# Prologue staging of the PEER key tables through DRAM, their first load into the arena, and ScalarE's evacuation order in the first step

A Trainium2 kernel in raw Bass, reviewed for correctness before it was run.

## The reference

~~~python
import math
import jax
import jax.numpy as jnp
from jax import lax
import numpy as np
D_MODEL = 1024
BATCH = 1
SEQ = 512
DEPTH = 2
MIX_WIDTH = D_MODEL
GDN_HEADS = 4
GDN_DK = D_MODEL // 8
GDN_DV = D_MODEL // 8
GDN_CONV = 4
GDN_CHUNK = 64
GDN_QK = GDN_HEADS * GDN_DK
GDN_V = GDN_HEADS * GDN_DV
SC_WIDTH = D_MODEL // 4
SC_CONV = 3
DIFF_HEADS = 4
DIFF_DV = D_MODEL // 16
DIFF_DQK = DIFF_DV // 2
DIFF_QK = DIFF_HEADS * 2 * DIFF_DQK
DIFF_V = DIFF_HEADS * DIFF_DV
ATTN_BLOCK = 128
REL_BUCKETS = 32
REL_MAX_DIST = 128
PEER_HEADS = 8
PEER_KEYS = 128
PEER_EXPERTS = PEER_KEYS * PEER_KEYS
PEER_TOPK = 16
PEER_DKEY = D_MODEL // 4
PEER_BLOCK = 128
EPS = 1e-6
IN_SPLITS = (GDN_QK, GDN_QK, GDN_V, GDN_V, GDN_HEADS, GDN_HEADS,
             SC_WIDTH, SC_WIDTH, SC_WIDTH,
             DIFF_QK, DIFF_QK, DIFF_V)
IN_WIDTH = 2 * GDN_QK + 2 * GDN_V + 2 * GDN_HEADS + 3 * SC_WIDTH + 2 * DIFF_QK + DIFF_V
kernel_name = 'hybrid_gdn_shortconv_diffattn_peer'
def rms_norm(x, gain):
    xf = x.astype(jnp.float32)
    y = xf * lax.rsqrt(jnp.mean(xf * xf, axis=-1, keepdims=True) + EPS)
    return (y * gain.astype(jnp.float32)).astype(x.dtype)
def l2_norm(x):
    xf = x.astype(jnp.float32)
    return (xf * lax.rsqrt(jnp.sum(xf * xf, axis=-1, keepdims=True) + EPS)).astype(x.dtype)
def causal_depthwise_conv(x, w):
    width, ch = w.shape
    return lax.conv_general_dilated(
        x, w[:, None, :].astype(x.dtype), window_strides=(1,), padding=[(width - 1, 0)],
        dimension_numbers=('NWC', 'WIO', 'NWC'), feature_group_count=ch)
def gated_delta_rule(q, k, v, g, beta):
    b, s, h, dk = q.shape
    dv = v.shape[-1]
    nc = s // GDN_CHUNK
    f32 = jnp.float32
    def chunks(t):
        t = t.reshape((b, nc, GDN_CHUNK, h) + t.shape[3:])
        return jnp.moveaxis(t, (1, 3), (0, 2))
    qc = chunks(q.astype(f32) * (dk ** -0.5))
    kc = chunks(k.astype(f32))
    vc = chunks(v.astype(f32))
    gc = jnp.cumsum(chunks(g.astype(f32)), axis=-1)
    bc = chunks(beta.astype(f32))
    idx = jnp.arange(GDN_CHUNK)
    tril = idx[:, None] >= idx[None, :]
    strict = idx[:, None] > idx[None, :]
    decay = jnp.exp(jnp.where(tril, gc[..., :, None] - gc[..., None, :], -jnp.inf))
    kb = kc * bc[..., None]
    vb = vc * bc[..., None]
    lower = jnp.where(strict, jnp.einsum('nbhid,nbhjd->nbhij', kb, kc) * decay, 0.0)
    eye = jnp.eye(GDN_CHUNK, dtype=f32)
    tmat = lax.linalg.triangular_solve(eye + lower, jnp.broadcast_to(eye, lower.shape),
                                       left_side=True, lower=True, unit_diagonal=True)
    u = jnp.einsum('nbhij,nbhjd->nbhid', tmat, vb)
    w = jnp.einsum('nbhij,nbhjd->nbhid', tmat, kb * jnp.exp(gc)[..., None])
    qk_intra = jnp.where(tril, jnp.einsum('nbhid,nbhjd->nbhij', qc, kc) * decay, 0.0)
    def step(state, inp):
        q_i, k_i, u_i, w_i, g_i, a_i = inp
        v_new = u_i - jnp.einsum('bhcd,bhde->bhce', w_i, state)
        o = (jnp.einsum('bhcd,bhde->bhce', q_i * jnp.exp(g_i)[..., None], state)
             + jnp.einsum('bhij,bhje->bhie', a_i, v_new))
        g_last = g_i[..., -1]
        state = (state * jnp.exp(g_last)[..., None, None]
                 + jnp.einsum('bhcd,bhce->bhde', k_i * jnp.exp(g_last[..., None] - g_i)[..., None], v_new))
        return state, o
    state0 = jnp.zeros((b, h, dk, dv), f32)
    _, o = lax.scan(step, state0, (qc, kc, u, w, gc, qk_intra))
    return jnp.moveaxis(o, (0, 2), (1, 3)).reshape(b, s, h, dv)
def gdn_mixer(q, k, v, z, b_logit, a_logit, conv_w, a_log, dt_bias, out_norm):
    bsz, s, _ = q.shape
    dt = q.dtype
    qkv = jax.nn.silu(causal_depthwise_conv(jnp.concatenate([q, k, v], axis=-1), conv_w))
    q, k, v = jnp.split(qkv, [GDN_QK, 2 * GDN_QK], axis=-1)
    q = l2_norm(q.reshape(bsz, s, GDN_HEADS, GDN_DK))
    k = l2_norm(k.reshape(bsz, s, GDN_HEADS, GDN_DK))
    v = v.reshape(bsz, s, GDN_HEADS, GDN_DV)
    beta = jax.nn.sigmoid(b_logit.astype(jnp.float32))
    g = -jnp.exp(a_log.astype(jnp.float32)) * jax.nn.softplus(a_logit.astype(jnp.float32) + dt_bias.astype(jnp.float32))
    o = gated_delta_rule(q, k, v, g, beta)
    o = rms_norm(o, out_norm) * jax.nn.silu(z.reshape(bsz, s, GDN_HEADS, GDN_DV).astype(jnp.float32))
    return o.reshape(bsz, s, GDN_V).astype(dt)
def short_conv_mixer(gate_b, gate_c, hx, conv_w):
    return gate_b * causal_depthwise_conv(gate_c * hx, conv_w)
def rel_bucket(rel):
    max_exact = REL_BUCKETS // 2
    n = jnp.maximum(rel, 0)
    large = max_exact + (jnp.log(jnp.maximum(n, max_exact).astype(jnp.float32) / max_exact)
                         / math.log(REL_MAX_DIST / max_exact) * (REL_BUCKETS - max_exact)).astype(jnp.int32)
    large = jnp.minimum(large, REL_BUCKETS - 1)
    return jnp.where(n < max_exact, n, large)
def diff_attention(q, k, v, q_gain, k_gain, lam_params, subln, rel_bias, lambda_init):
    bsz, s, _ = q.shape
    f32 = jnp.float32
    q = rms_norm(q.reshape(bsz, s, DIFF_HEADS, 2, DIFF_DQK), q_gain) * (DIFF_DQK ** -0.5)
    k = rms_norm(k.reshape(bsz, s, DIFF_HEADS, 2, DIFF_DQK), k_gain)
    v = v.reshape(bsz, s, DIFF_HEADS, DIFF_DV)
    lp = lam_params.astype(f32)
    lam = jnp.exp(jnp.sum(lp[0] * lp[1])) - jnp.exp(jnp.sum(lp[2] * lp[3])) + lambda_init
    nqb = s // ATTN_BLOCK
    qb = q.reshape(bsz, nqb, ATTN_BLOCK, DIFF_HEADS, 2, DIFF_DQK).transpose(1, 0, 3, 4, 2, 5)
    kt = k.transpose(0, 2, 3, 1, 4)
    vt = v.transpose(0, 2, 1, 3)
    k_pos = jnp.arange(s)
    def block(args):
        q_blk, i = args
        q_pos = i * ATTN_BLOCK + jnp.arange(ATTN_BLOCK)
        rel = q_pos[:, None] - k_pos[None, :]
        bias = jnp.moveaxis(rel_bias[rel_bucket(rel)], -1, 0).astype(f32)
        logits = jnp.einsum('bhmqd,bhmkd->bhmqk', q_blk, kt).astype(f32) + bias[None, :, None]
        logits = jnp.where(rel >= 0, logits, -jnp.inf)
        p = jax.nn.softmax(logits, axis=-1)
        attn = p[:, :, 0] - lam * p[:, :, 1]
        return jnp.einsum('bhqk,bhkd->bhqd', attn.astype(vt.dtype), vt)
    o = lax.map(block, (qb, jnp.arange(nqb)))
    o = o.transpose(1, 0, 3, 2, 4).reshape(bsz, s, DIFF_HEADS, DIFF_DV)
    o = rms_norm(o, subln) * (1.0 - lambda_init)
    return o.reshape(bsz, s, DIFF_V)
def peer_ffn(x, w_q, sub_keys, u_tab, v_tab):
    bsz, s, d = x.shape
    t = bsz * s
    xf = x.reshape(t, d)
    q = (xf @ w_q).reshape(t, PEER_HEADS, 2, PEER_DKEY // 2)
    scores = jnp.einsum('thpd,hpnd->thpn', q, sub_keys).astype(jnp.float32)
    s_top, i_top = lax.top_k(scores, PEER_TOPK)
    cand = (s_top[:, :, 0, :, None] + s_top[:, :, 1, None, :]).reshape(t, PEER_HEADS, PEER_TOPK * PEER_TOPK)
    cand_idx = (i_top[:, :, 0, :, None] * PEER_KEYS + i_top[:, :, 1, None, :]).reshape(t, PEER_HEADS, PEER_TOPK * PEER_TOPK)
    best, pos = lax.top_k(cand, PEER_TOPK)
    expert_idx = jnp.take_along_axis(cand_idx, pos, axis=-1)
    gates = jax.nn.softmax(best, axis=-1)
    nb = t // PEER_BLOCK
    def block(args):
        x_blk, idx_blk, g_blk = args
        hid = jax.nn.gelu(jnp.einsum('td,thkd->thk', x_blk, u_tab[idx_blk]), approximate=False)
        coef = (g_blk * hid.astype(jnp.float32)).astype(x_blk.dtype)
        return jnp.einsum('thk,thkd->td', coef, v_tab[idx_blk])
    out = lax.map(block, (xf.reshape(nb, PEER_BLOCK, d),
                          expert_idx.reshape(nb, PEER_BLOCK, PEER_HEADS, PEER_TOPK),
                          gates.reshape(nb, PEER_BLOCK, PEER_HEADS, PEER_TOPK)))
    return out.reshape(bsz, s, d)
def setup_inputs(seed: int = 0) -> dict:
    key = jax.random.key(seed)
    ks = jax.random.split(key, 20)
    f32 = jnp.float32
    def nrm(k, shape, scale):
        return jax.random.normal(k, shape, f32) * scale
    dt = jnp.exp(jax.random.uniform(ks[6], (DEPTH, GDN_HEADS), f32, math.log(1e-3), math.log(1e-1)))
    return {
        'x': nrm(ks[0], (BATCH, SEQ, D_MODEL), 1.0),
        'rel_bias': nrm(ks[1], (REL_BUCKETS, DIFF_HEADS), 0.5),
        'attn_norm': 1.0 + nrm(ks[2], (DEPTH, D_MODEL), 0.02),
        'w_in': nrm(ks[3], (DEPTH, D_MODEL, IN_WIDTH), D_MODEL ** -0.5),
        'gdn_conv': nrm(ks[4], (DEPTH, GDN_CONV, 2 * GDN_QK + GDN_V), GDN_CONV ** -0.5),
        'gdn_a_log': jnp.log(jax.random.uniform(ks[5], (DEPTH, GDN_HEADS), f32, 1.0, 16.0)),
        'gdn_dt_bias': dt + jnp.log(-jnp.expm1(-dt)),
        'gdn_out_norm': 1.0 + nrm(ks[7], (DEPTH, GDN_DV), 0.02),
        'sc_conv': nrm(ks[8], (DEPTH, SC_CONV, SC_WIDTH), SC_CONV ** -0.5),
        'diff_q_norm': 1.0 + nrm(ks[9], (DEPTH, DIFF_DQK), 0.02),
        'diff_k_norm': 1.0 + nrm(ks[10], (DEPTH, DIFF_DQK), 0.02),
        'diff_lambda': nrm(ks[11], (DEPTH, 4, DIFF_DQK), 0.1),
        'diff_subln': 1.0 + nrm(ks[12], (DEPTH, DIFF_DV), 0.02),
        'w_out': nrm(ks[13], (DEPTH, MIX_WIDTH, D_MODEL), MIX_WIDTH ** -0.5),
        'ffn_norm': 1.0 + nrm(ks[14], (DEPTH, D_MODEL), 0.02),
        'peer_wq': nrm(ks[15], (DEPTH, D_MODEL, PEER_HEADS * PEER_DKEY), D_MODEL ** -0.5),
        'peer_keys': nrm(ks[16], (DEPTH, PEER_HEADS, 2, PEER_KEYS, PEER_DKEY // 2), (PEER_DKEY // 2) ** -0.5),
        'peer_u': nrm(ks[17], (DEPTH, PEER_EXPERTS, D_MODEL), D_MODEL ** -0.5),
        'peer_v': nrm(ks[18], (DEPTH, PEER_EXPERTS, D_MODEL), 0.25),
    }
def reference(x, rel_bias, attn_norm, w_in, gdn_conv, gdn_a_log, gdn_dt_bias, gdn_out_norm,
              sc_conv, diff_q_norm, diff_k_norm, diff_lambda, diff_subln, w_out, ffn_norm,
              peer_wq, peer_keys, peer_u, peer_v):
    offsets = np.cumsum(IN_SPLITS)[:-1].tolist()
    h = x
    for l in range(DEPTH):
        lambda_init = 0.8 - 0.6 * math.exp(-0.3 * l)
        n = rms_norm(h, attn_norm[l])
        proj = n @ w_in[l]
        gq, gk, gv, gz, gb, ga, sb, sc, sh, dq, dk, dv = jnp.split(proj, offsets, axis=-1)
        y_gdn = gdn_mixer(gq, gk, gv, gz, gb, ga, gdn_conv[l], gdn_a_log[l], gdn_dt_bias[l], gdn_out_norm[l])
        y_sc = short_conv_mixer(sb, sc, sh, sc_conv[l])
        y_diff = diff_attention(dq, dk, dv, diff_q_norm[l], diff_k_norm[l], diff_lambda[l],
                                diff_subln[l], rel_bias, lambda_init)
        mixed = jnp.concatenate([y_gdn.astype(h.dtype), y_sc.astype(h.dtype), y_diff.astype(h.dtype)], axis=-1)
        h = h + mixed @ w_out[l]
        h = h + peer_ffn(rms_norm(h, ffn_norm[l]), peer_wq[l], peer_keys[l], peer_u[l], peer_v[l])
    return h
_drawn_inputs = setup_inputs
def setup_inputs(seed=0):
    import zlib
    import numpy as np
    out = dict(_drawn_inputs(seed))
    spreads = {}
    factors = {'gdn_out_norm': 3.085, 'diff_q_norm': 3.234, 'diff_k_norm': 3.213, 'diff_subln': 3.407}
    for name, (base, spread) in spreads.items():
        noise = np.random.default_rng([zlib.crc32(name.encode()), seed]).standard_normal(out[name].shape)
        drawn = base * np.exp(spread * noise) if base else spread * noise
        out[name] = jnp.asarray(drawn.astype(out[name].dtype))
    for name, factor in factors.items():
        out[name] = (out[name] * factor).astype(out[name].dtype)
    return out
~~~

## The kernel before

This version passed the check below.

Parts that the change does not touch are left out, as marked.

~~~python
import math
from contextlib import ExitStack
import concourse.bass as bass
import numpy as np
from concourse import mybir
P = 128
D = 1024
SEQ = 512
DEPTH = 2
TILES = SEQ // P
PAIRS = DEPTH * TILES
KC = D // P
EPS = 1e-6
GH = 4
TAPS = 4
SC_TAPS = 3
IN_W = 3592
C_Z, C_B, C_A, C_SC, C_DQ, C_DV = 1536, 2048, 2052, 2056, 2824, 3336
BLK = IN_W // 8
BUCKETS = 32
MASK_ROW = BUCKETS
ROWS_OH = 64
MASKED = -1e30
GW = 1024
STRIP = 512
STRIP_IN = 640
EXPERTS = 16384
TOPK = 16
PH = 8
K = PH * TOPK
UNIT = 4
HALF = K // 2
NV = HALF // UNIT
SLOTS = 15
HELD = (('wq', 0, 0), ('wq', 0, 2), ('wq', 0, 4), ('wq', 0, 6), ('wq', 1, 0), ('wq', 1, 2), ('wq', 1, 4), ('wq', 1, 6))
LEVELS = 7
WSLOTS = 4
PG, PA, P_CW, P_SW, P_ON, P_QG, P_SUB, P_NA, P_DT, P_LAM = 0, 1024, 1032, 1080, 1086, 1214, 1278, 1342, 1346, 1350
P_W = 1351
MODE = ("solo", "follow") + ("lead", "follow") * 3
FRONT = {0: (0,), 2: (2, 3), 4: (4, 5), 6: (6, 7)}
BACK = {0: (1,)}
TAILS = {t: (t,) for t in range(PAIRS)}
# ... lines 44 to 47 left out
WIDE = 2
PIECES = 8
PIECE = KC // PIECES * WIDE * 512
OUT_ORDER = (4, 5, 0, 1, 2, 3, 6, 7)
# ... lines 52 to 58 left out
def opens(t):
    return t % TILES == 0
def groups_of(part):
    return sorted({i // WIDE for i in part})
# ... lines 63 to 93 left out
BANKS = 4
WEIGHTS = [(t, kind, g, who) for t in range(PAIRS) for kind, g, who in weights_of(t)]
FIRST_ITEM = {(kind, g, k): PIECES * i for i, (t, kind, g, who) in enumerate(WEIGHTS) for k in who}
PRODUCT = {banks_of(kind, g, who)[-1]: PIECES * i + PIECES for i, (t, kind, g, who) in enumerate(WEIGHTS)}
HELD_AT = {}
# ... lines 99 to 102 left out
EARLY = 5 * PIECES
def buffers():
    loads, arrives, last, count, turn = {}, {}, {}, {}, 0
    for i in range(PIECES * len(WEIGHTS)):
        layer, kept = WEIGHTS[i // PIECES][3][0] // TILES, False
        if i in HELD_AT:
            b = WSLOTS + HELD_AT[i]
            kept = last.get(b, -1) in HELD_AT and WEIGHTS[last[b] // PIECES][3][0] // TILES == layer
        elif i < EARLY:
            b = i % (WSLOTS + len(HELD))
# ... lines 113 to 118 left out
LOADS, ARRIVES = buffers()
ALL_BANKS = [n for t in range(PAIRS) for n in order_of_banks(t)]
BANK = {n: (i % BANKS, i // BANKS + 1) for i, n in enumerate(ALL_BANKS)}
FIRST_OUT = banks_of("op", 0, TAILS[0])
BANK.update({"ba.0": (BANKS + 1, 1), FIRST_OUT[0]: (BANKS, 1), FIRST_OUT[1]: (BANKS + 1, 2)})
FULL = {}
# ... lines 125 to 128 left out
TIMES = {"mx_ready": LEVELS, "eg_ready": 3, "gate_arg": 2, "g_ready": 2, "lg_ready": 8, "exp_ready": 8, "attn_ready": 4,
# ... lines 130 to 132 left out
SELECT = ""
PLAN = {
# ... lines 135 to 158 left out
ORDER = schedule()
ROWS = [(kind, k, n) for t in ORDER for _, kind, k, n, _ in ORDER[t] for _ in range({"U": 1, "V": UNIT}.get(kind, 0))]
OUTPUT_AT = {"lg0": (0, 1, 2, 3), "y": (4, 5), "pv0": (6,), "pv1": (7,), "pv3": (8, 9, 10, 11)}
STRIPS_AT = {"kbT": 0, "X0": 1, "D1": 2, "D2": 3}
STRIPS_BACK = {"X0": 0, "L1": 1, "L2": 2, "L3": 3}
KEYS_AT = {"L4": (0,), "D4": (1,), "D5": (2,), "D6": (3,), "wT": (4,), "nm": (5, 6, 7)}
KEYS_BACK = {"L6": (0, 1), "wT": (2,), "vn": (3,), "y": (4,), "mT": (5, 6, 7)}
QUARTER = P // UNIT
WBUFS = 4
AHEAD = 2
def build(nc, x, rel_bias, attn_norm, w_in, gdn_conv, gdn_a_log, gdn_dt_bias, gdn_out_norm, sc_conv, diff_q_norm,
          diff_k_norm, diff_lambda, diff_subln, w_out, ffn_norm, peer_wq, peer_keys, peer_u, peer_v,
          bucket_onehot, out, strip_scr, keys_scr, par_scr, proj_scr):
    f32, i32, u32 = mybir.dt.float32, mybir.dt.int32, mybir.dt.uint32
    ALU = mybir.AluOpType
    ACT = mybir.ActivationFunctionType
    AX = mybir.AxisListType.X
    ctx = ExitStack()
    with ctx:
        def sb(name, cols, dt=f32):
            return ctx.enter_context(nc.sbuf_tensor(name, [P, cols], dt))
        def sem(name):
            return ctx.enter_context(nc.semaphore(name))
        hbuf = sb("hbuf", TILES * D)
        ring = sb("ring", SLOTS * D)
        held = sb("held", len(HELD) * PIECE)
        par1, lam2, taps, sctaps, keys_in = ring[:, 0:P_W], ring[:, 2368:2624], ring[:, 2688:4224], ring[:, 4224:4480], ring[:, 4480:8576]
        bucket_of, bias_of, bias_wide, sketch, keys_out = ring[:, 8576:9600], ring[:, 9600:9604], ring[:, 9664:10176], ring[:, 10240:10896], ring[:, 11008:15104]
        sT_first, xs_first, gates_w, gates_in = ring[:, 1408:2176], ring[:, 2176:2436], ring[:, 15104:15168], ring[:, 15168:15176]
        gbc_first, ya_first, yb_first = ring[:, 2688:3200], ring[:, 3200:3456], ring[:, 3456:3712]
        wring = sb("wring", WSLOTS * PIECE)
        nT = sb("nT", D)
        n2A = sb("n2A", D)
        proj, projB = sb("proj", IN_W), sb("projB", IN_W)
        par = sb("par", P_W)
        state = sb("state", GH * P)
        strip = sb("strip", 4 * STRIP)
        keyT = sb("keyT", 2 * SEQ)
        vcache = sb("vcache", TILES * 256)
        ident = sb("ident", P)
        triu = sb("triu", P)
        ones = sb("ones", P)
        depth = sb("depth", P)
        stack = sb("stack", QUARTER)
        wv = sb("wv", WBUFS * UNIT * QUARTER)
        idxU, idxR = (sb("idxU0", K, i32), sb("idxU1", K, i32)), sb("idxR", K, i32)
        gateU = (sb("gateU0", K), sb("gateU1", K))
        hid, coefR = sb("hid", K), sb("coefR", K)
        small = sb("small", 224)
        ar = sb("arena", 4096)
        work = [ctx.enter_context(nc.psum_tensor(f"work{b}", [P, 512], f32)) for b in range(BANKS)]
        accs = ctx.enter_context(nc.psum_tensor("accs", [P, D], f32))
        n2U = ctx.enter_context(nc.psum_tensor("n2U", [P, D], f32))
        acc = [accs[:, 512 * c:512 * c + 512] for c in range(2)]
        idle = acc + [n2U[:, 512 * c:512 * c + 512] for c in range(2)]
        work += idle[2:]
        S = {n: sem(n) for n in (
            "var_ready", "sd_ready", "h1_copied", "h2_copied", "ssq1_ready", "ssq2_ready", "normed1", "normed2",
            "conv_done", "silu_done", "gate_arg", "gate_exp", "gate_ln", "g_ready", "gc_ready",
            "eg_ready", "et_arg", "et_ready", "qk_scaled", "kb_ready", "qg_ready", "kd_ready", "mx_ready", "TT_ready",
            "at_ready", "z_silu", "y_ready", "ysc_ready", "dqk_ready", "kv_stored",
            "lg_ready", "exp_ready", "attn_ready", "yd_ready", "acc_read", "gb_sig",
            "dve_chain", "par_loaded", "keys_loaded", "gates_arg", "gates_exp", "gelu_ready", "gated", "coef_ready")}
        full = [sem(f"bank_full{b}") for b in range(BANKS + len(FIRST_OUT))]
        free = [sem(f"bank_free{b}") for b in range(BANKS + len(FIRST_OUT))]
        row_in = [sem(f"row{r}") for r in range(SLOTS)]
        idx_first = sem("idx_first")
        usedU, usedV, idx_ready, idxR_ready, blocks_ready = sem("usedU"), sem("usedV"), sem("idx_ready"), sem("idxR_ready"), sem("blocks_ready")
        wrow = [sem(f"weights{i}") for i in range(WSLOTS)]
        held_in = [sem(f"held{i}") for i in range(len(HELD))]
        w_used = sem("w_used")
        act_end, pe_end, step_go, dve_drained, drained_tick = sem("act_end"), sem("pe_end"), sem("step_go"), sem("dve_drained"), sem("pool_tick")
        out_done, out_ready = sem("out_done"), sem("out_ready")
        pro_load, pro_bias, pro_misc, pro_pool, pro_dve, pro_pe, pro_scr, pro_done = (sem(n) for n in (
            "pro_load", "pro_bias", "pro_misc", "pro_pool", "pro_dve", "pro_pe", "pro_scr", "pro_done"))
        pro_key, pro_keyT, pro_act, pro_exp, pro_lam = (sem(n) for n in ("pro_key", "pro_keyT", "pro_act", "pro_exp", "pro_lam"))
        pro_strip, pro_gain, pro_taps, pro_rest = sem("pro_strip"), sem("pro_gain"), sem("pro_taps"), sem("pro_rest")
        pro_gates = sem("pro_gates")
        pro_chain, met, pro_ffn = sem("pro_chain"), sem("steps_met"), sem("pro_ffn")
        def v3(ap, b, c):
            return ap.rearrange("p (b c) -> p b c", b=b, c=c)
        def rep(ap, axis, n):
            s = list(ap.shape)
            return ap.unsqueeze(axis).to_broadcast(s[:axis] + [n] + s[axis:])
        def layer(j):
            return j // TILES
        def cut(ap, size, i):
            return ap[:, i * size:(i + 1) * size]
        conv_x, conv_y, sT, xs = ar[:, 0:1572], ar[:, 1572:3108], ar[:, 3108:3876], ar[:, 0:260]
        sq, kb, qhT, khT, kbT, qgT = ar[:, 0:1024], ar[:, 1024:1536], ar[:, 1536:2048], ar[:, 2048:2560], ar[:, 2560:3072], ar[:, 3072:3584]
        mxb, tm, mxa, xm, lt, et = ar[:, 0:512], ar[:, 512:1024], qhT, khT, kbT, ar[:, 3584:4096]
        ttm = proj[:, 0:512]
        gbc, nwT, vnew, osb = proj[:, 0:512], mxb, xm, mxa
        qn, kn, vb = proj[:, 0:512], proj[:, 512:1024], proj[:, 1024:1536]
        nTk = n2A[:]
        lgs, aTs, qTa, dsq = ar[:, 2048:4096], ar[:, 0:1024], n2A[:, 0:256], n2A[:, 256:768]
        od, odsq = proj[:, 0:256], proj[:, 256:512]
        keysT, qTp, cand, onehot, junk = ar[:, 0:2048], ar[:, 2048:4096], ar[:, 0:2048], ar[:, 2048:4096], nT[:]
        def best_of(k):
            return raw(k)[:, 2816:2944]
        second = projB[:, 0:D]
        ssq, var, sd, rstd = small[:, 0:16], small[:, 16:32], small[:, 32:48], small[:, 48:64]
        beta, xa, g, ga1, ga2 = small[:, 64:68], small[:, 68:72], small[:, 72:76], small[:, 76:80], small[:, 80:84]
        gc, gl, eg, egl, ed, gdif = small[:, 84:88], small[:, 88:92], small[:, 92:96], small[:, 96:100], small[:, 100:104], small[:, 104:108]
        lmax, lneg, lsum, lrec = small[:, 108:116], small[:, 116:124], small[:, 124:132], small[:, 132:140]
        lcoef, gsum = small[:, 140:144], small[:, 146:154]
        grec = small[:, 154:162]
        hist, shist, iota16, spare = small[:, 162:198], small[:, 198:202], small[:, 202:218], small[:, 218:220]
        w_in_d = w_in.rearrange("l (k p) n -> l p k n", p=P)
        w_out_d = w_out.rearrange("l (k p) n -> l p k n", p=P)
        wq_d = peer_wq.rearrange("l (k p) n -> l p k n", p=P)
        uT = peer_u.rearrange("l e d -> (l e) d")
        vT = peer_v.rearrange("l e d -> (l e) d")
        def wslot(i, n):
            deep, b = KC // PIECES, ARRIVES[i][0]
            buf = cut(wring, PIECE, b) if b < WSLOTS else cut(held, PIECE, b - WSLOTS)
            return buf[:, 0:deep * n].rearrange("p (k n) -> p k n", k=deep)
        def piece_in(i):
            b, count = ARRIVES[i]
            return (wrow + held_in)[b], count
        def steps(step):
            for t in range(PAIRS):
                step(t)
            step(PAIRS)
        def raw(k):
            return (proj, projB)[k % 2]
        def n2(k):
            return n2A
        def mixed(k, piece):
            kc = OUT_ORDER[piece]
            return nT[:, kc * P:(kc + 1) * P]
        def normed(k, kc):
            return nT[:, kc * P:(kc + 1) * P]
        def par_of(l):
            return (par[:], par1)[l]
        def halves(ap, c):
            return ap[:, HALF * c:HALF * c + HALF].rearrange("p (j q) -> p q j", q=UNIT)
        def quarter(i):
            return slice(QUARTER * i, QUARTER * i + QUARTER)
        def columns(c, o):
            return slice(HALF * c + NV * o, HALF * c + NV * o + NV)
        def row_count(row):
            return 16 * (row // SLOTS + 1)
        def first_columns(k, c):
            return k == 0 and c == 0
        def keys_wide(k):
            return P * (k % TILES + 1)
        block = ctx.enter_context(nc.Block())
        @block.sync
        def _(sp):
            h3, x3 = hbuf[:].rearrange("p (t d) -> p t d", t=TILES), x[0].rearrange("(t p) d -> p t d", p=P)
            sp.dma_start(h3[:, 0:1], x3[:, 0:1]).then_inc(pro_load, 16)
            sp.dma_start(par[:, PA:PA + KC], attn_norm[0].rearrange("(k p) -> p k", p=P), allow_slow_non_contiguous=True).then_inc(pro_gain, 16)
            sp.dma_start(bucket_of[0:ROWS_OH], bucket_onehot).then_inc(pro_bias, 16)
            sp.dma_start(bias_of[0:BUCKETS], rel_bias).then_inc(pro_bias, 16)
            def tables():
                sp.wait_ge(pro_act, 8)
                for h in range(4):
                    sp.dma_start(strip_scr[h][:, 0:STRIP_IN], keys_out[:, h * GW:h * GW + STRIP_IN]).then_inc(pro_scr, 16)
                sp.wait_ge(pro_scr, 16 * 4)
                for h in range(4):
                    src = strip_scr[h].rearrange("p n -> (p n)")[127:127 + P * (GW - 1)].rearrange("(p n) -> p n", n=GW - 1)[:, 0:STRIP]
                    sp.dma_start(strip[:, h * STRIP:(h + 1) * STRIP], src).then_inc(pro_strip, 16)
                sp.wait_ge(pro_done, 1)
                sp.wait_ge(pro_ffn, 32)
                sp.dma_start(par_scr[1], par1).then_inc(pro_scr, 16)
            for i in range(PIECES * len(WEIGHTS)):
                t, kind, g, who = WEIGHTS[i // PIECES]
                k0 = OUT_ORDER[i % PIECES] if kind == "op" else i % PIECES
                if i == 4 * PIECES:
                    sp.dma_start(v3(keys_in, 32, P), peer_keys.rearrange("l h p n d -> n (l h p) d")).then_inc(pro_key, 16)
                    sp.dma_start(h3[:, 1:TILES], x3[:, 1:TILES]).then_inc(pro_rest, 16)
                if i == EARLY:
                    tables()
                if i not in LOADS:
                    continue
                b, last = LOADS[i]
                if last is not None:
                    sp.wait_ge(w_used, last + 1)
                src, n = {"pj": (w_in_d, WIDE * BLK), "op": (w_out_d, WIDE * 512), "wq": (wq_d, WIDE * 512)}[kind]
                sp.dma_start(wslot(i, n), src[layer(who[0]):layer(who[0]) + 1, :, k0:k0 + KC // PIECES, n * g:n * g + n].rearrange("o p k n -> p (o k) n")
                             ).then_inc((wrow + held_in)[b], 16)
            out_d = out[0].rearrange("(t p) d -> p t d", p=P)
            sp.wait_ge(out_ready, 1)
            sp.dma_start(out_d[:, 0:TILES - 1], h3[:, 0:TILES - 1]).then_inc(out_done, 16)
            sp.wait_ge(out_ready, 2)
            sp.dma_start(out_d[:, TILES - 1:TILES], h3[:, TILES - 1:TILES]).then_inc(out_done, 16)
            sp.wait_ge(out_done, 32)
        @block.gpsimd
        def _(pool):
            n = [0]
            def link(ins):
                n[0] += 1
                ins.then_inc(pro_pool, 1)
                pool.wait_ge(pro_pool, n[0])
            link(nc.gpsimd.memset(spare, 0.0))
            link(nc.gpsimd.memset(ident[:], 0.0))
            link(nc.gpsimd.affine_select(out=ident[:], in_=ident[:], compare_op=ALU.not_equal, fill=1.0, base=0, pattern=[[-1, P]], channel_multiplier=1))
            link(nc.gpsimd.memset(ones[:], 1.0))
            link(nc.gpsimd.affine_select(out=triu[:], in_=ones[:], compare_op=ALU.is_ge, fill=0.0, base=0, pattern=[[1, P]], channel_multiplier=-1))
            link(nc.gpsimd.affine_select(out=sketch[:, 0:128], in_=ones[:], compare_op=ALU.is_gt, fill=0.0, base=0, pattern=[[1, P]], channel_multiplier=-1))
            link(nc.gpsimd.iota(sketch[:, 128:256].bitcast(i32), [[1, P]], base=0, channel_multiplier=0))
            link(nc.gpsimd.iota(sketch[:, 256:384].bitcast(i32), [[0, P]], base=0, channel_multiplier=1))
            link(nc.gpsimd.iota(sketch[:, 640:656].bitcast(i32), [[1, TOPK]], base=0, channel_multiplier=0))
            link(nc.gpsimd.memset(keyT[:], 0.0))
            link(nc.gpsimd.memset(vcache[:], 0.0))
            link(nc.gpsimd.memset(state[:], 0.0))
            link(nc.gpsimd.memset(hist, 0.0))
            link(nc.gpsimd.memset(shist, 0.0))
            for l in range(DEPTH):
                if l:
                    pool.dma_start(par_of(l)[:, PA:PA + KC], attn_norm[l].rearrange("(k p) -> p k", p=P), allow_slow_non_contiguous=True).then_inc(pro_misc, 16)
                for d, src in ((P_ON, gdn_out_norm[l]), (P_QG, diff_q_norm[l]), (P_QG + 32, diff_k_norm[l]), (P_SUB, diff_subln[l]),
                               (P_NA, gdn_a_log[l]), (P_DT, gdn_dt_bias[l])):
                    w = src.shape[0]
                    pool.dma_start(par_of(l)[:, d:d + w], src.partition_broadcast(P)).then_inc(pro_misc, 16)
                pool.dma_start(lam2[:, l * P:l * P + P], diff_lambda[l].rearrange("a b -> (a b)").partition_broadcast(P)).then_inc(pro_misc, 16)
                if l == 0:
                    pool.dma_start(taps[0:8], gdn_conv.rearrange("l t c -> (l t) c")).then_inc(pro_misc, 16)
                    pool.dma_start(sctaps[0:6], sc_conv.rearrange("l t c -> (l t) c")).then_inc(pro_misc, 16)
            pool.wait_ge(pro_done, 1)
            for l in range(DEPTH):
                pool.dma_start(par_of(l)[:, PG:PG + D], ffn_norm[l].partition_broadcast(P)).then_inc(pro_ffn, 16)
            seen = {"U": 0, "V": 0}
            def slot_free(row):
                if row < SLOTS:
                    return
                kind, k, n = ROWS[row - SLOTS]
                done = {"U": K, "V": 2 * NV}[kind] * k + n + 1
                if seen[kind] >= done:
                    return
                seen[kind] = done
                pool.wait_ge({"U": usedU, "V": usedV}[kind], done)
            def gather(table, idx, row):
# ... lines 393 to 412 left out
        def _(act):
# ... lines 414 to 452 left out
            def front(t, mix):
# ... lines 454 to 460 left out
                if not lead:
                    mix("n1")
                if t == TILES:
                    act.wait_ge(S["par_loaded"], 16)
                for k in front_of(t):
                    for i in range(2):
                        got_normed(f"nT{i}.{k}", (nTk if k % 2 else nT)[:, 512 * i:512 * i + 512], i)
            def stage_a(t, mix):
# ... lines 469 to 492 left out
                def levels():
                    mix("X0")
                    for m in range(1, LEVELS):
# ... lines 496 to 498 left out
                        if m == LEVELS - 1:
                            w = filled(f"dT.{k}")
                            jj = k % TILES
                            nc.scalar.activation(qTa, w[:, 0:256], ACT.Copy)
                            kdst = v3(keyT[:], 2, SEQ)[:, :, jj * P:(jj + 1) * P]
# ... lines 504 to 536 left out
                    empty("ba.0", gates_in, 8)
                    exps()
                    act.wait_ge(S["gate_arg"], 1)
                    nc.scalar.activation(ga1, ga1, ACT.Exp).then_inc(S["gate_exp"], 1)
                    act.wait_ge(S["gate_arg"], 2)
                    nc.scalar.activation(ga2, ga1, ACT.Ln).then_inc(S["gate_ln"], 1)
                    nc.scalar.activation(beta, gates_in[:, 0:4], ACT.Sigmoid).then_inc(S["gb_sig"], 1)
                    proj_out(1)
                    decays()
                    turned_in()
                    decay_exps()
                    table(ACT.Silu)
                    silus()
                    proj_out(2)
                    b, o = BANK[f"pj4.{k}"]
                    act.wait_ge(free[b], o)
                    silu_z()
                    for i in range(2):
                        got(f"cN{i}.{k}", proj[:, 512 * i:512 * i + 512])
                    table(ACT.Sqrt)
                    root(8)
                    proj_out(3)
                    got(f"cN2.{k}", proj[:, 1024:1536])
                    got(f"qhT.{k}", qhT)
                    got(f"khT.{k}", khT)
                    got(f"kbT.{k}", kbT)
                    got(f"sT0.{k}", sT_first[:, 0:512])
                    empty(f"sT1.{k}", sT_first[:, 512:768], 256)
                    levels()
                    return
                proj_out(0)
                proj_out(1)
                turned_in()
                mix("xT")
                proj_out(2)
                act.wait_ge(S["gate_arg"], nth("gate_arg", k))
                nc.scalar.activation(beta, X[:, C_B:C_B + 4], ACT.Sigmoid).then_inc(S["gb_sig"], 1)
                nc.scalar.activation(ga1, ga1, ACT.Exp).then_inc(S["gate_exp"], 1)
                act.wait_ge(S["gate_arg"], nth("gate_arg", k, 2))
                nc.scalar.activation(ga2, ga1, ACT.Ln).then_inc(S["gate_ln"], 1)
                silus()
                silu_z()
                proj_out(3)
                got(f"sT0.{k}", sT[:, 0:512])
                empty(f"sT1.{k}", sT[:, 512:768], 256)
                mix("conv")
                decays()
                decay_exps()
                for i in range(3):
                    got(f"cN{i}.{k}", proj[:, 512 * i:512 * i + 512])
                mix("cN")
                root(8)
                mix("kbT")
                got(f"qhT.{k}", qhT)
                got(f"khT.{k}", khT)
                got(f"kbT.{k}", kbT)
                if not opens(k):
                    got(f"qgT.{k}", qgT)
                levels()
            turns = [0]
            def stage_t(t, mix):
                tails = TAILS[t]
                mix("op0")
                mix("op1")
                act.wait_ge(w_used, PRODUCT[f"op1.{tails[-1]}"])
                def keys_load():
                    act.dma_start(keysT, keys_scr[layer(t):layer(t) + 1].rearrange("o p n -> p (o n)")).then_inc(S["keys_loaded"], 16)
                if t:
                    keys_load()
                mix("nm")
                for k in tails:
                    act.wait_ge(S["h2_copied"], nth("h2_copied", k))
                    nc.scalar.activation(junk, n2(k)[:], ACT.Square, accum_out=ssq[:, 0:1]).then_inc(S["ssq2_ready"], 1)
                    root(1)
                if t == 0:
                    prepare("mT")
                    act.wait_ge(pro_keyT, 8)
                    for l in range(DEPTH):
                        act.dma_start(keys_scr[l], keys_out[:, 2048 * l:2048 * l + 2048]).then_inc(pro_scr, 16)
                for k in tails:
                    for i in range(2):
                        got(f"mT{i}.{k}", nT[:, 512 * i:512 * i + 512])
                for k in back_of(t):
                    act.wait_ge(pro_rest, 16)
                    first_norm(k, hbuf[:, k * D:(k + 1) * D], projB[:, 0:D])
                    act.wait_ge(S["normed1"], nth("normed1", k))
                if t == 0:
                    act.wait_ge(pro_scr, 16 * 7)
                    keys_load()
                for part in score_parts(t):
                    for g in groups_of(part):
                        for i in part:
                            if i in blocks_of(g):
                                mix(f"wq{i}")
                        for k in tails:
                            for i in part:
                                if i in blocks_of(g):
                                    got(f"wq{i}.{k}", raw(k)[:, 512 * i:512 * i + 512])
                    for k in tails:
                        for i in part:
                            got(f"qT{i}.{k}", qTp[:, 512 * i:512 * i + 512])
                        for i in part:
                            got(f"sc{i}.{k}", raw(k)[:, 512 * i:512 * i + 512])
                mix("sc")
                def second_out(g):
                    for f in back_of(t):
                        for b in blocks_of(g):
                            empty(f"pj{b}.{f}", raw(f)[:, b * BLK:(b + 1) * BLK], BLK)
                for f in back_of(t):
                    for i in range(2):
                        got_normed(f"nT{i}.{f}", nT[:, 512 * i:512 * i + 512], i)
                if t == TILES - 1:
                    act.wait_ge(S["normed2"], nth("normed2", t))
                    act.dma_start(par[:], par_scr[1:2].rearrange("o p n -> p (o n)")).then_inc(S["par_loaded"], 16)
                for k in tails:
                    r = "rs"[len(tails) > 1 and k == tails[-1]]
                    for c in range(2):
                        for i in range(8):
                            mix(f"{r}{11 * c + i}")
                        second_out(2 * c)
                        act.wait_ge(S["gates_arg"], nth("gates_arg", k, c + 1))
                        b = best_of(k)[:, HALF * c:HALF * c + HALF]
                        nc.scalar.activation(b, b, ACT.Exp).then_inc(S["gates_exp"], 1)
                        for i in range(8, 11):
                            mix(f"{r}{11 * c + i}")
                        second_out(2 * c + 1)
            def by_quarter(dst, src, c):
                for q in range(UNIT):
                    for o in range(UNIT):
                        ins = nc.scalar.activation(halves(dst, c)[quarter(o), q, :], src[quarter(q), columns(c, o)], ACT.Copy)
                return ins
            def row_numbers(k, c):
                if k:
                    act.wait_ge(usedV, 2 * NV * (k - 1) + NV * (c + 1))
                act.wait_ge(idx_ready, nth("idx_ready", k, c + 1))
                by_quarter(idxR[:], idxU[k % 2], c).then_inc(idxR_ready, 1)
            def coefs(k, c):
                act.wait_ge(S["gated"], nth("gated", k, c + 1))
                by_quarter(coefR[:], hid, c).then_inc(S["coef_ready"], 1)
            def gelu(k, c):
                act.wait_ge(usedU, K * k + HALF * (c + 1))
                h = hid[:, HALF * c:HALF * c + HALF]
                nc.scalar.activation(h, h, ACT.Gelu).then_inc(S["gelu_ready"], 1)
            def exps():
                act.wait_ge(pro_misc, 16 * 17)
                for l in range(DEPTH):
                    na = par_of(l)[:, P_NA:P_NA + 4]
                    nc.scalar.activation(na, na, ACT.Exp).then_inc(pro_exp, 1)
                act.wait_ge(pro_lam, 1)
                nc.scalar.activation(small[:, 0:4], small[:, 0:4], ACT.Exp).then_inc(pro_exp, 1)
            def strips_out(h):
                for i in (2 * h, 2 * h + 1):
                    n = (512, STRIP_IN - 512)[i % 2]
                    act.wait_ge(pro_pe, i + 1)
                    nc.scalar.activation(keys_out[:, 512 * i:512 * i + n], idle[i % 4][:, 0:n], ACT.Copy).then_inc(pro_act, 1)
            def keys_back(i):
                if i == 0:
                    act.wait_ge(pro_scr, 16 * 4)
                act.wait_ge(pro_pe, 9 + i)
                nc.scalar.activation(keys_out[:, 512 * i:512 * i + 512], acc[i % 2], ACT.Copy).then_inc(pro_keyT, 1)
            def prepare(name):
                if name in STRIPS_BACK:
                    strips_out(STRIPS_BACK[name])
                for i in KEYS_BACK.get(name, ()):
                    keys_back(i)
            def table(function):
                nc.scalar.activation(spare[:, 1:2], spare[:, 0:1], function)
            act.dma_start(v3(gates_w, KC, 8), w_in_d[0:1, :, :, C_B:C_B + 8].rearrange("o p k n -> p (o k) n")).then_inc(pro_gates, 16)
            act.wait_ge(pro_pool, 1)
            table(ACT.Square)
            act.drain().then_inc(act_end, 1)
            act.wait_ge(step_go, 1)
            act.sem_inc(met, 1)
            def step(t):
                def mix(name):
                    if t == 0:
                        prepare(name)
                    for where, kind, k, n, _ in ORDER[t]:
                        if where != name:
                            continue
                        if kind == "V":
                            blocks_to(k, n)
                        if kind == "G":
                            gelu(k, n)
                        if kind == "R":
                            row_numbers(k, n)
                        if kind == "C":
                            coefs(k, n)
                if t == PAIRS:
                    mix("end")
                    return
# ... lines 728 to 733 left out
        def _(pe):
# ... lines 735 to 790 left out
            def stage_a(t, mix):
# ... lines 792 to 861 left out
                if not opens(k):
                    pe.wait_ge(S["qg_ready"], k - k // TILES)
                    flip(f"qgT.{k}", blocks(qn, 4))
                pe.wait_ge(S["mx_ready"], nth("mx_ready", k))
# ... lines 866 to 998 left out
            def gate_columns():
                pe.wait_ge(pro_gates, 16)
                w = fill("ba.0")
                for kc in range(KC):
# ... lines 1003 to 1023 left out
            def key_columns(i):
# ... lines 1025 to 1027 left out
                if i >= 2:
                    pe.wait_ge(pro_keyT, i - 1)
                for a in range(4):
                    b = 4 * i + a
# ... lines 1032 to 1075 left out
        def _(dve):
            count = {}
            V = nc.vector
# ... lines 1079 to 1133 left out
            def stage_a(t, mix):
                k, X = t, raw(t)
                jj, front = k % TILES, front_of(t)
                last = jj == TILES - 1
                if front:
                    link(V.tensor_copy(proj[:, 0:1024], cut(hbuf, D, jj)), "h1_copied")
# ... lines 1140 to 1142 left out
                for f in front:
                    if f % 2:
                        link(V.tensor_copy(n2A[:], cut(hbuf, D, f % TILES)), "h1_copied")
                    at = n2A[:] if f % 2 else proj[:, 0:1024]
                    first_norm(f, at, at)
# ... lines 1148 to 1217 left out
                else:
                    for b in range(4):
                        mix(f"pj{b}")
                    for i in range(3):
                        emptied(f"xT{i}.{k}")
                    if k == TILES:
                        dve.wait_ge(S["par_loaded"], 16)
                    tap_first()
# ... lines 1226 to 1348 left out
            def stage_t(t, mix):
# ... lines 1350 to 1352 left out
                for k in tails:
                    for i in range(2):
                        w, fr = filled(f"op{i}.{k}")
                        hh = hbuf[:, k % TILES * D + 512 * i:k % TILES * D + 512 * i + 512]
                        link(V.tensor_tensor(hh, hh, w[:], ALU.add), fr)
                for k in tails:
                    link(V.tensor_copy(n2(k)[:], cut(hbuf, D, k % TILES)), "h2_copied")
                mix("nm")
                if t == 0:
# ... lines 1362 to 1432 left out
            def sums_in(k):
                dve.wait_ge(usedV, 2 * NV * (k + 1))
                hh = cut(hbuf, D, k % TILES)
                link(V.tensor_tensor(hh, hh, accs[:], ALU.add), "acc_read")
            def gated_by(k, c):
# ... lines 1438 to 1478 left out
            def prepare():
# ... lines 1480 to 1491 left out
                dve.wait_ge(pro_misc, 16 * 17)
                for l in range(DEPTH):
                    dl = lam2[:, l * P:(l + 1) * P]
                    for i in range(2):
# ... lines 1496 to 1498 left out
                dve.wait_ge(pro_taps, 1)
                for l in range(DEPTH):
                    pl = par_of(l)
                    plink(V.tensor_copy(v3(pl[:, P_CW:P_CW + 48], 12, TAPS), v3(accs[:, 0:96], 12, 8)[:, :, TAPS * l:TAPS * l + TAPS]))
# ... lines 1503 to 1508 left out
                dve.wait_ge(pro_exp, 3)
                for l in range(DEPTH):
                    pl = par_of(l)
                    init = 0.8 - 0.6 * math.exp(-0.3 * l)
# ... lines 1513 to 1522 left out
_INS = ["x", "rel_bias", "attn_norm", "w_in", "gdn_conv", "gdn_a_log", "gdn_dt_bias", "gdn_out_norm", "sc_conv", "diff_q_norm",
# ... lines 1524 to 1535 left out
def kernel(**inputs):
# ... lines 1537 to 1542 left out
    for name in _INS + ["bucket_onehot"]:
        a = _np.ascontiguousarray(inputs[name] if name in inputs else _bucket_onehot())
        arrays[f"in_{name}"] = a
        args.append(nc.dram_tensor(f"in_{name}", a.shape, _mybir.dt.from_np(a.dtype), kind="ExternalInput").ap())
    args.append(nc.dram_tensor("out_0", (1, SEQ, D), _mybir.dt.float32, kind="ExternalOutput").ap())
    args.append(nc.dram_tensor("strip_scr", (4, P, GW), _mybir.dt.float32).ap())
    args.append(nc.dram_tensor("keys_scr", (DEPTH, P, 2048), _mybir.dt.float32).ap())
    args.append(nc.dram_tensor("par_scr", (DEPTH, P, P_W), _mybir.dt.float32).ap())
    args.append(nc.dram_tensor("proj_scr", (P, IN_W), _mybir.dt.float32).ap())
# ... lines 1552 to 1555 left out
~~~

## The change

The transposed key table of layer 0 is now written to `keys_scr[0]` by the sync queue as soon as its four pieces exist, on a semaphore of its own. ScalarE can then load `keysT` in step 0 at the same early point as in every other step. Layer 1's table is still written by ScalarE, and its completion is awaited only when layer 1 begins. In the first step the first gate `Exp` also moves ahead of one projection evacuation, so that the gates are ready sooner.

~~~diff
--- before.py
+++ after.py
@@ -232,9 +232,9 @@
         pro_load, pro_bias, pro_misc, pro_pool, pro_dve, pro_pe, pro_scr, pro_done = (sem(n) for n in (
             "pro_load", "pro_bias", "pro_misc", "pro_pool", "pro_dve", "pro_pe", "pro_scr", "pro_done"))
         pro_key, pro_keyT, pro_act, pro_exp, pro_lam = (sem(n) for n in ("pro_key", "pro_keyT", "pro_act", "pro_exp", "pro_lam"))
         pro_strip, pro_gain, pro_taps, pro_rest = sem("pro_strip"), sem("pro_gain"), sem("pro_taps"), sem("pro_rest")
-        pro_gates = sem("pro_gates")
+        pro_gates, pro_keys0 = sem("pro_gates"), sem("pro_keys0")
         pro_chain, met, pro_ffn = sem("pro_chain"), sem("steps_met"), sem("pro_ffn")
         def v3(ap, b, c):
             return ap.rearrange("p (b c) -> p b c", b=b, c=c)
         def rep(ap, axis, n):
@@ -321,8 +321,10 @@
                     sp.dma_start(strip[:, h * STRIP:(h + 1) * STRIP], src).then_inc(pro_strip, 16)
                 sp.wait_ge(pro_done, 1)
                 sp.wait_ge(pro_ffn, 32)
                 sp.dma_start(par_scr[1], par1).then_inc(pro_scr, 16)
+                sp.wait_ge(pro_keyT, 4)
+                sp.dma_start(keys_scr[0], keys_out[:, 0:2048]).then_inc(pro_keys0, 16)
             for i in range(PIECES * len(WEIGHTS)):
                 t, kind, g, who = WEIGHTS[i // PIECES]
                 k0 = OUT_ORDER[i % PIECES] if kind == "op" else i % PIECES
                 if i == 4 * PIECES:
@@ -600,30 +602,29 @@
                 mix("op1")
                 act.wait_ge(w_used, PRODUCT[f"op1.{tails[-1]}"])
                 def keys_load():
                     act.dma_start(keysT, keys_scr[layer(t):layer(t) + 1].rearrange("o p n -> p (o n)")).then_inc(S["keys_loaded"], 16)
-                if t:
-                    keys_load()
+                if t == 0:
+                    act.wait_ge(pro_keys0, 16)
+                if t == TILES:
+                    act.wait_ge(pro_scr, 16 * 6)
+                keys_load()
                 mix("nm")
                 for k in tails:
                     act.wait_ge(S["h2_copied"], nth("h2_copied", k))
                     nc.scalar.activation(junk, n2(k)[:], ACT.Square, accum_out=ssq[:, 0:1]).then_inc(S["ssq2_ready"], 1)
                     root(1)
                 if t == 0:
                     prepare("mT")
                     act.wait_ge(pro_keyT, 8)
-                    for l in range(DEPTH):
-                        act.dma_start(keys_scr[l], keys_out[:, 2048 * l:2048 * l + 2048]).then_inc(pro_scr, 16)
+                    act.dma_start(keys_scr[1], keys_out[:, 2048:4096]).then_inc(pro_scr, 16)
                 for k in tails:
                     for i in range(2):
                         got(f"mT{i}.{k}", nT[:, 512 * i:512 * i + 512])
                 for k in back_of(t):
                     act.wait_ge(pro_rest, 16)
                     first_norm(k, hbuf[:, k * D:(k + 1) * D], projB[:, 0:D])
                     act.wait_ge(S["normed1"], nth("normed1", k))
-                if t == 0:
-                    act.wait_ge(pro_scr, 16 * 7)
-                    keys_load()
                 for part in score_parts(t):
                     for g in groups_of(part):
                         for i in part:
                             if i in blocks_of(g):
@@ -652,12 +653,15 @@
                     r = "rs"[len(tails) > 1 and k == tails[-1]]
                     for c in range(2):
                         for i in range(8):
                             mix(f"{r}{11 * c + i}")
-                        second_out(2 * c)
+                        if c:
+                            second_out(2)
                         act.wait_ge(S["gates_arg"], nth("gates_arg", k, c + 1))
                         b = best_of(k)[:, HALF * c:HALF * c + HALF]
                         nc.scalar.activation(b, b, ACT.Exp).then_inc(S["gates_exp"], 1)
+                        if c == 0:
+                            second_out(0)
                         for i in range(8, 11):
                             mix(f"{r}{11 * c + i}")
                         second_out(2 * c + 1)
             def by_quarter(dst, src, c):
~~~

## The check

The check is the build for the chip, then a run in the instruction-level simulator with its race detector on. The run must end, and the outputs must be finite and agree with the reference within bounds. The ways it can end:

A. it passes
B. a data race: two accesses to the same memory (SBUF, PSUM or DRAM) that nothing orders, a PSUM bank conflict among them
C. a semaphore race: a wait that different increments can meet, or an increment or clear that is not ordered with a wait and can change what the wait sees
D. deadlock or hang: instructions wait on each other for ever, whether the build finds the cycle, the simulator stops, or the run times out
E. NaN or inf turns up in an output or on the way
F. wrong values: finite, but they differ from the reference by more than the check allows
G. a read of memory that was never written or still holds another tile's data, or an access out of bounds
H. the build refuses the kernel: no space, an operand or instruction that the hardware rules do not allow, or a check of the builder such as low-precision accumulation
I. the chip stops the program with an error

## The review, before the run

**Counts on `pro_scr`.** The four strip stores, the `par_scr[1]` store and the `keys_scr[1]` store now give 6 × 16 = 96. The new wait `act.wait_ge(pro_scr, 16 * 6)` at `t == TILES` can be met and names all of them. The waits for 64 in `tables()` and `keys_back(0)` can only be met by the four strips, because the fifth store is issued behind the same wait. No wait for 112 appears in the code shown. `pro_keys0` has one producer and one wait for 16. These are safe.

**Sync queue stall.** `sp.wait_ge(pro_keyT, 4)` sits in `tables()`, at piece 40. By the load order, the 40 pieces before it should be four `pj` groups and one `op` group. `pro_keyT` reaches 4 at ScalarE's `"vn"` (`KEYS_BACK` gives 0 and 1 at `L6`, 2 at `wT`, 3 at `vn`), which precedes `op`. Only `wq` and later weights wait behind it. ScalarE reaches its `pro_keys0` wait after `vn`, so no cycle is visible.

**Source and target of the layer 0 table.** Pieces 0 to 3 of `keys_out` are complete at count 4. ScalarE writes pieces 4 to 7 in disjoint columns. The DRAM write and read of `keys_scr[0]` are ordered by `pro_keys0`.

**Arena.** `keysT` is `ar[:, 0:2048]`. It is loaded after `w_used` covers `op1`, the same point as in steps 1 to 7. No step 0 use of that range after `op1` is visible.

**Evacuation order.** `second_out(0)` moves behind the `gates_arg` wait and the `Exp`. It writes `projB` and the `Exp` works in `proj`. VectorE's gate argument does not appear to need the banks that `second_out(0)` frees.

**What the removed wait also ordered.** The old `act.wait_ge(pro_scr, 16 * 7)` did more than guard the table load. It stood before the scores, so every gather that depends on `idx_first` or `idx_ready` followed the completion of all seven scratch stores. Those stores read from `ring`, and the gathers overwrite `ring`.

- `keys_out` is `ring[:, 11008:15104]`, so the source of `act.dma_start(keys_scr[1], keys_out[:, 2048:4096])` is columns 13056 to 15103.
- A ring slot is 1024 columns, so that source lies in slots 12, 13 and 14.
- `slot_free` returns at once for `row < SLOTS`, so gather rows 12 to 14 wait on nothing for their slots.
- The gathers need indices, which need scores. That chain now passes through `pro_keys0`, not through the completion of the layer 1 store.
- ScalarE issues the store before the scores, but issue is not completion. The first wait on it is at `t == TILES`, four steps later.

The store's read and the pool's write of slots 12 to 14 are therefore unordered. In time the 1 MiB store almost surely ends first, so values would be right. A detector that follows semaphores would still report it.

**The parameter store has the same weakness.** `par1` is `ring[:, 0:P_W]`, in slots 0 and 1. Its store to `par_scr[1]` signals only `pro_scr`, while rows 0 and 1 overwrite those slots. At `t == TILES - 1` ScalarE loads `par` from `par_scr[1:2]` after waiting only on `normed2`. The wait for 96 comes one step later. The later `pro_keys0` store on the same queue shows only that the parameter store was issued. The Trainium skill's page "DMA: Bandwidth & Descriptors" says that sharing a queue does not order dependent transfers, and that the completion semaphore is what to wait on. The layer 1 store lacks even this indirect cover.

**Numerics, shapes, dtypes.** The two `keys_scr` halves are the same [128, 2048] fp32 blocks as before. Nothing changes in the arithmetic.

The least trusted place is the `keys_scr[1]` store, whose source is recycled as gather slots without a wait on its completion. The remaining chance of a pass rests on an ordering in the omitted gather code, or on a detector that does not track the source of a pending DMA.

A 0.25, B 0.64, C 0.03, D 0.04, E 0.005, F 0.015, G 0.015, H 0.005, I 0.00.

Forecast: B.

## The result

The version failed with a data race.

~~~text
RaceCondition: Single-core race (core 0)
WRITE(ring) without proper synchronization with prior op READ(ring) that updates pro_scr to 96, but this WRITE only waited on pro_scr >= 80. Both are SDMA packets (numbered per (queue, engine) ring, over the whole run, in the order their producers registered them): prior is packets on HWDGE queue of Activation (qActDynamicHW) engines 0,1,2,3,4,5,6,7,8,9,10,11,12,13,14,15 (#2 on engine 0); current is packets on SWDGE queue 0 (qPoolDynamic) engines 0,1,2,3,4,5,6,7,8,9,10,11,12,13,14,15 (#31 on engine 0): different DMA queues, and nothing but a waited semaphore orders packets across queues. Remed [cut]
Prior Instruction I-8373 : ACT DMACopy wait:S[pro_keyT]>=8 out=[dt.float32@keys_scr_set+262144:[[2048, 128], [1, 2048]]] in=[dt.float32@ring_set+13056:[[15360, 128], [1, 2048]]] queue=qActDynamicHW mode=Copy oob_is_err=True cce_op=AluOpType.bypass single_packet=False ant_dge_precooked=True  update:S[pro_scr]+=16
Current Instruction I-765 :  PL DMACopy out=[dt.float32@ring_set+12288:[[15360, 128], [1, 1024]]] in=[dt.float32@in_peer_u_set:[[1024, 32768], [1, 1024]], dt.int32@idxU0_set+12:[[128, 128], [1, 1]], R[Pool_last_index_763]] queue=qPoolDynamic mode=Copy oob_is_err=True cce_op=AluOpType.bypass single_packet=False ant_dge_precooked=False  update:S[row12]+=16
~~~

## The repair

A later version passed the same check. Against the failing version:

~~~diff
--- before.py
+++ after.py
@@ -599,37 +599,37 @@
             def stage_t(t, mix):
                 tails = TAILS[t]
                 mix("op0")
                 mix("op1")
                 act.wait_ge(w_used, PRODUCT[f"op1.{tails[-1]}"])
                 def keys_load():
                     act.dma_start(keysT, keys_scr[layer(t):layer(t) + 1].rearrange("o p n -> p (o n)")).then_inc(S["keys_loaded"], 16)
                 if t == 0:
                     act.wait_ge(pro_keys0, 16)
-                if t == TILES:
-                    act.wait_ge(pro_scr, 16 * 6)
                 keys_load()
                 mix("nm")
                 for k in tails:
                     act.wait_ge(S["h2_copied"], nth("h2_copied", k))
                     nc.scalar.activation(junk, n2(k)[:], ACT.Square, accum_out=ssq[:, 0:1]).then_inc(S["ssq2_ready"], 1)
                     root(1)
                 if t == 0:
                     prepare("mT")
                     act.wait_ge(pro_keyT, 8)
                     act.dma_start(keys_scr[1], keys_out[:, 2048:4096]).then_inc(pro_scr, 16)
                 for k in tails:
                     for i in range(2):
                         got(f"mT{i}.{k}", nT[:, 512 * i:512 * i + 512])
                 for k in back_of(t):
                     act.wait_ge(pro_rest, 16)
                     first_norm(k, hbuf[:, k * D:(k + 1) * D], projB[:, 0:D])
                     act.wait_ge(S["normed1"], nth("normed1", k))
+                if t == 0:
+                    act.wait_ge(pro_scr, 16 * 6)
                 for part in score_parts(t):
                     for g in groups_of(part):
                         for i in part:
                             if i in blocks_of(g):
                                 mix(f"wq{i}")
                         for k in tails:
                             for i in part:
                                 if i in blocks_of(g):
                                     got(f"wq{i}.{k}", raw(k)[:, 512 * i:512 * i + 512])
~~~

## Which parts matter

Each of these was run through the same check:

- only the part of the repair at lines 608 to 609 (from `if t == TILES:`) of the failing version: failed with a data race, as before
- only the part of the repair at lines 627 to 627 (from `for part in score_parts(t):`) of the failing version: passed the check

## Why

The change removed a wait that had two duties and replaced only one of them.

**The two users of the same bytes.** `keys_out` is `ring[:, 11008:15104]`. The ScalarE store `act.dma_start(keys_scr[1], keys_out[:, 2048:4096]).then_inc(pro_scr, 16)` therefore reads ring columns 13056 to 15103. The tool's prior instruction shows this: it waits on `S[pro_keyT]>=8`, reads `ring_set+13056` and writes `keys_scr_set+262144`, which is 128 × 2048, the start of `keys_scr[1]`.

The current instruction is a GpSimd gather from `peer_u` that writes `ring_set+12288`, 1024 columns, and updates `row12`. Since 12288 is 12 × 1024, it fills slot 12, columns 12288 to 13311. The overlap is columns 13056 to 13311, 256 columns in every partition.

**Why nothing orders them.** `slot_free` returns at once for `row < SLOTS`, so row 12 waits on nothing for its slot. Its ordering has to come through its indices, which come from the scores. Before the change, ScalarE stood at `act.wait_ge(pro_scr, 16 * 7)` ahead of the step 0 scores. That count (four strips, one parameter store, two key stores) held the scores back until all seven stores had finished reading `ring`.

The change moves the layer 0 store to `pro_keys0`, deletes that wait, and puts `act.wait_ge(pro_scr, 16 * 6)` at `t == TILES`. In step 0 ScalarE now issues the layer 1 store and goes on to the scores without waiting for it. The six stores left on `pro_scr` make 96, the value that the tool gives to the layer 1 store. The gather is credited with only 80.

**Why row 12 is the one named.** Slots 10 and 11 end at column 12287, so within `keys_out` they touch only the layer 0 half, whose store ScalarE awaits through `pro_keys0`. Slot 12 is the first to reach column 13056. Slots 13 and 14 overlap the same source, although the message names only row 12.

**The repair.** The line that cures it is `act.wait_ge(pro_scr, 16 * 6)` under `if t == 0:` before the score loop. The run with that part alone passed. The value 96 needs all six stores, so ScalarE cannot evacuate step 0's `wq` products or scores, and no gather index can follow, until the read of `ring` is complete. This is a real ordering and not a silenced check. The early `keys_load()` stays where the change put it.

Deleting the wait at `t == TILES` has no part in the cure. That deletion alone failed with a data race as before. With the step 0 wait present it is redundant, because ScalarE has already seen 96.

The `pro_keys0` handoff and the moved `second_out(0)` are unchanged in the passing version, so they are not at fault.

**Not settled.** The omitted gather code hides the exact path from scores to the pool. No printed wait names 80, so the credit may come from an omitted wait, or from an awaited DMA that follows the parameter store on the same queue, such as the `pro_keys0` store.

## On a chip

The hazard is real on a chip: the Trainium skill's page "DMA: Bandwidth & Descriptors" says that the completion semaphore is the ordering a kernel author has between DMAs, so a late store could copy `peer_u` rows into `keys_scr[1]` and spoil layer 1's key table. By the code the 1 MiB store is issued before step 0's score work, so it would probably finish first in most runs. No chip run is shown.

## The review in hindsight

The forecast was right, and so was the place. The deciding step was to ask "What the removed wait also ordered" and then to turn `keys_out[:, 2048:4096]` into ring columns 13056 to 15103 and slots 12, 13 and 14. Together with `slot_free` returning early for `row < SLOTS`, that predicts the pair that the tool names.

One paragraph claims too much. It says that the parameter store "has the same weakness" and that `pro_keys0` "shows only that the parameter store was issued". The same skill page says that a DMA's semaphore increment is a strongly ordered write, which lands only after every earlier write from that SDMA engine. Both stores span 128 partitions and so, by that page's rule, use all 16 engines. A full `pro_keys0` count therefore does show that the earlier parameter store has landed. The tool agrees in outcome: it credits the gather with `pro_scr >= 80` and does not name slots 0 and 1. The repair does not test this point separately, because its wait for 96 in step 0 covers the parameter store as well.

## What to carry to other kernels

When a wait on a completion semaphore is moved later or split, list every buffer that its stores read as well as what they write, and find who next overwrites each source. When a DMA on another queue is to overwrite a DMA's source, treat that source as in use until a wait shows that the first DMA has completed; issuing it earlier in program order does not by itself protect the source from the later DMA. Where scratch is carved out of a ring, convert its columns into slot numbers and check the first-lap writes, which often have no wait for a free slot.
